# Gated-delta scan: query-times-state products issued earlier on PE, and first-visit output copies moved from the Vector engine to the Scalar engine

A Trainium2 kernel in raw Bass, reviewed for correctness before it was run.

## The reference

~~~python
import math
import jax
import jax.numpy as jnp
from jax import lax
import numpy as np
D_MODEL = 1024
BATCH = 1
SEQ = 512
DEPTH = 2
GRID_W = 64
CTX_LEN = 256
HEAD_DIM = 64
A_HEADS = 8
A_KV_HEADS = 2
B_HEADS = 8
WIN_R = 8
WIN_C = 16
C_HEADS = 4
C_DK = 128
C_DV = 128
CONV_K = 5
CHUNK = 64
Q_BLOCK = 128
D_FF = 4 * D_MODEL
N_BRANCH = 3
ROPE_BASE = 10000.0
EPS = 1e-6
A_Q = A_HEADS * HEAD_DIM
A_KV = A_KV_HEADS * HEAD_DIM
B_W = B_HEADS * HEAD_DIM
C_K = C_HEADS * C_DK
C_V = C_HEADS * C_DV
BRANCH_W = A_Q
IN_SPLITS = (A_Q, A_KV, A_KV, B_W, B_W, B_W, 2 * C_K + C_V, C_V, 2 * C_HEADS, 2 * C_HEADS, N_BRANCH * D_MODEL)
IN_OFFSETS = [int(o) for o in np.cumsum(IN_SPLITS)[:-1]]
N_IN = sum(IN_SPLITS)
F32 = jnp.float32
kernel_name = 'hybrid_dit_gqa_natten_gdelta'
def rms_norm(x, gain):
    xf = x.astype(F32)
    y = xf * lax.rsqrt(jnp.mean(xf * xf, axis=-1, keepdims=True) + EPS)
    return (y * gain.astype(F32)).astype(x.dtype)
def l2_norm(x):
    xf = x.astype(F32)
    return (xf * lax.rsqrt(jnp.sum(xf * xf, axis=-1, keepdims=True) + EPS)).astype(x.dtype)
def modulate(h, shift, scale):
    return h * (1 + scale) + shift
def heads(a, n):
    return a.reshape(*a.shape[:-1], n, a.shape[-1] // n)
def axial_rope(n_tok):
    t = jnp.arange(n_tok)
    row = (t // GRID_W).astype(F32)
    col = (t % GRID_W).astype(F32)
    axis_dim = HEAD_DIM // 2
    freqs = ROPE_BASE ** (-jnp.arange(0, axis_dim, 2, dtype=F32) / axis_dim)
    ang = jnp.concatenate([row[:, None] * freqs, col[:, None] * freqs], axis=-1)
    return jnp.cos(ang), jnp.sin(ang)
def apply_rope(x, cos, sin):
    xf = x.astype(F32).reshape(*x.shape[:-1], HEAD_DIM // 2, 2)
    x0, x1 = xf[..., 0], xf[..., 1]
    c, s = cos[:, None, :], sin[:, None, :]
    out = jnp.stack([x0 * c - x1 * s, x0 * s + x1 * c], axis=-1)
    return out.reshape(x.shape).astype(x.dtype)
def gqa_attend(q, k, v):
    s = jnp.einsum('bqhgd,bkhd->bhgqk', q, k).astype(F32) * (q.shape[-1] ** -0.5)
    p = jax.nn.softmax(s, axis=-1).astype(v.dtype)
    o = jnp.einsum('bhgqk,bkhd->bqhgd', p, v)
    return o.reshape(*o.shape[:2], -1)
def gqa_latent(q, k, v, kc, vc):
    B, S, H, dh = q.shape
    hkv = k.shape[2]
    k_all = jnp.concatenate([k, kc], axis=1)
    v_all = jnp.concatenate([v, vc], axis=1)
    qb = q.reshape(B, S // Q_BLOCK, Q_BLOCK, hkv, H // hkv, dh).swapaxes(0, 1)
    o = lax.map(lambda qi: gqa_attend(qi, k_all, v_all), qb)
    return o.swapaxes(0, 1).reshape(B, S, H * dh)
def neighbourhood_index(n_tok):
    rows = n_tok // GRID_W
    win_r = min(WIN_R, rows)
    t = jnp.arange(n_tok)
    r, col = t // GRID_W, t % GRID_W
    r0 = jnp.clip(r - win_r // 2, 0, rows - win_r)
    c0 = jnp.clip(col - WIN_C // 2, 0, GRID_W - WIN_C)
    kr = r0[:, None, None] + jnp.arange(win_r)[None, :, None]
    kcl = c0[:, None, None] + jnp.arange(WIN_C)[None, None, :]
    idx = (kr * GRID_W + kcl).reshape(n_tok, win_r * WIN_C)
    bidx = ((kr - r[:, None, None] + WIN_R - 1) * (2 * WIN_C - 1)
            + (kcl - col[:, None, None] + WIN_C - 1)).reshape(n_tok, win_r * WIN_C)
    return idx, bidx
def neighbourhood_latent(q, k, v, kc, vc, rpb):
    B, S, H, dh = q.shape
    idx, bidx = neighbourhood_index(S)
    nb = S // Q_BLOCK
    rpb_flat = rpb.reshape(H, -1)
    scale = dh ** -0.5
    def block(args):
        qi, ii, bi = args
        kg = jnp.take(k, ii, axis=1)
        vg = jnp.take(v, ii, axis=1)
        s_loc = jnp.einsum('bqhd,bqkhd->bhqk', qi, kg).astype(F32) * scale + rpb_flat[:, bi].astype(F32)[None]
        s_ctx = jnp.einsum('bqhd,bchd->bhqc', qi, kc).astype(F32) * scale
        p = jax.nn.softmax(jnp.concatenate([s_loc, s_ctx], axis=-1), axis=-1).astype(v.dtype)
        nk = ii.shape[-1]
        return (jnp.einsum('bhqk,bqkhd->bqhd', p[..., :nk], vg)
                + jnp.einsum('bhqc,bchd->bqhd', p[..., nk:], vc))
    qb = q.reshape(B, nb, Q_BLOCK, H, dh).swapaxes(0, 1)
    o = lax.map(block, (qb, idx.reshape(nb, Q_BLOCK, -1), bidx.reshape(nb, Q_BLOCK, -1)))
    return o.swapaxes(0, 1).reshape(B, S, H * dh)
def short_conv(x, w):
    y = lax.conv_general_dilated(x, w[:, None, :].astype(x.dtype), window_strides=(1,),
                                 padding=[(CONV_K // 2, CONV_K // 2)],
                                 dimension_numbers=('NWC', 'WIO', 'NWC'),
                                 feature_group_count=x.shape[-1])
    return jax.nn.silu(y)
def gdn_features(qkv, beta_raw, a_raw, conv_w, a_log, dt_bias):
    qkv = short_conv(qkv, conv_w)
    q, k, v = jnp.split(qkv, [C_K, 2 * C_K], axis=-1)
    q = l2_norm(heads(q, C_HEADS))
    k = l2_norm(heads(k, C_HEADS))
    v = heads(v, C_HEADS)
    beta = jax.nn.sigmoid(heads(beta_raw, 2).astype(F32))
    g = -jnp.exp(a_log.astype(F32)) * jax.nn.softplus(heads(a_raw, 2).astype(F32) + dt_bias.astype(F32))
    return q, k, v, beta, g
def gated_delta_chunked(q, k, v, beta, g, state0, with_output):
    B, T, H, dk = k.shape
    dv = v.shape[-1]
    n = T // CHUNK
    def chunks(a):
        a = a.astype(F32).reshape(B, n, CHUNK, H, *a.shape[3:])
        return jnp.moveaxis(a, 3, 2).swapaxes(0, 1)
    kc, vc, bc = chunks(k), chunks(v), chunks(beta)
    gc = jnp.cumsum(chunks(g), axis=-1)
    lower = jnp.tril(jnp.ones((CHUNK, CHUNK), dtype=bool))
    strict = jnp.tril(jnp.ones((CHUNK, CHUNK), dtype=bool), -1)
    decay = jnp.exp(jnp.where(lower, gc[..., :, None] - gc[..., None, :], -jnp.inf))
    kb = kc * bc[..., None]
    nil = jnp.where(strict, -jnp.einsum('nbhid,nbhjd->nbhij', kb, kc) * decay, 0.0)
    tinv = jnp.eye(CHUNK, dtype=F32) + nil
    power = nil
    for _ in range(int(math.log2(CHUNK)) - 1):
        power = power @ power
        tinv = tinv + tinv @ power
    w_v = tinv @ (vc * bc[..., None])
    k_cd = tinv @ (kb * jnp.exp(gc)[..., None])
    g_last = gc[..., -1]
    k_dec = kc * jnp.exp(g_last[..., None] - gc)[..., None]
    xs = (w_v, k_cd, k_dec, g_last)
    if with_output:
        qc = chunks(q) * (dk ** -0.5)
        xs = xs + (qc * jnp.exp(gc)[..., None], jnp.einsum('nbhid,nbhjd->nbhij', qc, kc) * decay)
    def step(state, inp):
        wv, kcd, kd, gl = inp[:4]
        v_new = wv - jnp.einsum('bhck,bhkv->bhcv', kcd, state)
        new_state = state * jnp.exp(gl)[..., None, None] + jnp.einsum('bhck,bhcv->bhkv', kd, v_new)
        if with_output:
            qd, aqk = inp[4:]
            o = jnp.einsum('bhck,bhkv->bhcv', qd, state) + jnp.einsum('bhij,bhjv->bhiv', aqk, v_new)
            return new_state, o
        return new_state, None
    state, outs = lax.scan(step, state0, xs)
    if not with_output:
        return None, state
    return outs.transpose(1, 0, 3, 2, 4).reshape(B, T, H, dv), state
def bidir_gated_delta(feat, cfeat, need_ctx):
    q, k, v, beta, g = feat
    cq, ck, cv, cbeta, cg = cfeat
    zero = jnp.zeros((k.shape[0], C_HEADS, C_DK, C_DV), F32)
    def flip(a):
        return jnp.flip(a, axis=1)
    oc_f, s_f = gated_delta_chunked(cq, ck, cv, cbeta[:, :, 0], cg[:, :, 0], zero, need_ctx)
    o_f, _ = gated_delta_chunked(q, k, v, beta[:, :, 0], g[:, :, 0], s_f, True)
    oc_r, s_r = gated_delta_chunked(flip(cq), flip(ck), flip(cv), flip(cbeta[:, :, 1]), flip(cg[:, :, 1]), zero, need_ctx)
    o_r, _ = gated_delta_chunked(flip(q), flip(k), flip(v), flip(beta[:, :, 1]), flip(g[:, :, 1]), s_r, True)
    o = o_f + flip(o_r)
    oc = oc_f + flip(oc_r) if need_ctx else None
    return o, oc
def gdn_output(o, z, o_norm):
    y = rms_norm(o, o_norm) * jax.nn.silu(heads(z, C_HEADS).astype(F32))
    return y.reshape(z.shape).astype(z.dtype)
def merge_branches(o_a, o_b, o_c, gate_raw, w_branch, w_out):
    br = jnp.einsum('btnc,ncd->btnd', jnp.stack([o_a, o_b, o_c], axis=-2), w_branch)
    gates = jax.nn.sigmoid(heads(gate_raw, N_BRANCH))
    return jnp.sum(gates * br, axis=-2) @ w_out
def sq_relu_mlp(h, w1, w2):
    return jnp.square(jax.nn.relu(h @ w1)) @ w2
def trunk_layer(x, xc, mod, mod_c, params, cos, sin, need_ctx):
    (norm_mix, w_in, q_norm_a, k_norm_a, rpb_b, conv_c, a_log_c, dt_bias_c, o_norm_c,
     w_branch, w_out, norm_ffn, w_ffn1, w_ffn2) = params
    sh_m, sc_m, gt_m, sh_f, sc_f, gt_f = jnp.split(mod, 6, axis=-1)
    csh_m, csc_m, cgt_m, csh_f, csc_f, cgt_f = jnp.split(mod_c, 6, axis=-1)
    h = modulate(rms_norm(x, norm_mix), sh_m, sc_m)
    hc = modulate(rms_norm(xc, norm_mix), csh_m, csc_m)
    (qa, ka, va, qb, kb, vb, qkv_c, z_c, beta_c, a_c, gate) = jnp.split(h @ w_in, IN_OFFSETS, axis=-1)
    (cqa, cka, cva, cqb, ckb, cvb, cqkv_c, cz_c, cbeta_c, ca_c, cgate) = jnp.split(hc @ w_in, IN_OFFSETS, axis=-1)
    qa = apply_rope(rms_norm(heads(qa, A_HEADS), q_norm_a), cos, sin)
    ka = apply_rope(rms_norm(heads(ka, A_KV_HEADS), k_norm_a), cos, sin)
    cka = rms_norm(heads(cka, A_KV_HEADS), k_norm_a)
    cva = heads(cva, A_KV_HEADS)
    o_a = gqa_latent(qa, ka, heads(va, A_KV_HEADS), cka, cva)
    ckb = heads(ckb, B_HEADS)
    cvb = heads(cvb, B_HEADS)
    o_b = neighbourhood_latent(heads(qb, B_HEADS), heads(kb, B_HEADS), heads(vb, B_HEADS), ckb, cvb, rpb_b)
    feat = gdn_features(qkv_c, beta_c, a_c, conv_c, a_log_c, dt_bias_c)
    cfeat = gdn_features(cqkv_c, cbeta_c, ca_c, conv_c, a_log_c, dt_bias_c)
    o_c, oc_c = bidir_gated_delta(feat, cfeat, need_ctx)
    o_c = gdn_output(o_c, z_c, o_norm_c)
    x = x + gt_m * merge_branches(o_a, o_b, o_c, gate, w_branch, w_out)
    x = x + gt_f * sq_relu_mlp(modulate(rms_norm(x, norm_ffn), sh_f, sc_f), w_ffn1, w_ffn2)
    if need_ctx:
        B, Lc = xc.shape[:2]
        cqa_h = rms_norm(heads(cqa, A_HEADS), q_norm_a).reshape(B, Lc, A_KV_HEADS, A_HEADS // A_KV_HEADS, HEAD_DIM)
        oc_a = gqa_attend(cqa_h, cka, cva)
        oc_b = gqa_attend(heads(cqb, B_HEADS)[:, :, :, None, :], ckb, cvb)
        oc_c = gdn_output(oc_c, cz_c, o_norm_c)
        xc = xc + cgt_m * merge_branches(oc_a, oc_b, oc_c, cgate, w_branch, w_out)
        xc = xc + cgt_f * sq_relu_mlp(modulate(rms_norm(xc, norm_ffn), csh_f, csc_f), w_ffn1, w_ffn2)
    return x, xc
def setup_inputs(seed: int = 0) -> dict:
    key = jax.random.key(seed)
    ks = jax.random.split(key, 24)
    def nrm(k, shape, scale):
        return scale * jax.random.normal(k, shape, F32)
    def gain(k, shape):
        return 1.0 + 0.02 * jax.random.normal(k, shape, F32)
    dt = jnp.exp(jax.random.uniform(ks[10], (DEPTH, 2, C_HEADS), F32, math.log(1e-3), math.log(1e-1)))
    return {
        'x': nrm(ks[0], (BATCH, SEQ, D_MODEL), 1.0),
        'c': nrm(ks[1], (BATCH, D_MODEL), 1.0),
        'ctx': nrm(ks[2], (BATCH, CTX_LEN, D_MODEL), 1.0),
        'c_ctx': nrm(ks[3], (D_MODEL,), 1.0),
        'w_mod': nrm(ks[4], (DEPTH, D_MODEL, 6 * D_MODEL), 0.5 * D_MODEL ** -0.5),
        'b_mod': nrm(ks[5], (DEPTH, 6 * D_MODEL), 0.01),
        'norm_mix': gain(ks[6], (DEPTH, D_MODEL)),
        'w_in': nrm(ks[7], (DEPTH, D_MODEL, N_IN), D_MODEL ** -0.5),
        'q_norm_a': gain(ks[8], (DEPTH, HEAD_DIM)),
        'k_norm_a': gain(ks[9], (DEPTH, HEAD_DIM)),
        'rpb_b': nrm(ks[11], (DEPTH, B_HEADS, 2 * WIN_R - 1, 2 * WIN_C - 1), 0.1),
        'conv_c': nrm(ks[12], (DEPTH, CONV_K, 2 * C_K + C_V), CONV_K ** -0.5),
        'a_log_c': jnp.log(jax.random.uniform(ks[13], (DEPTH, 2, C_HEADS), F32, 1.0, 16.0)),
        'dt_bias_c': dt + jnp.log(-jnp.expm1(-dt)),
        'o_norm_c': gain(ks[14], (DEPTH, C_DV)),
        'w_branch': nrm(ks[15], (DEPTH, N_BRANCH, BRANCH_W, D_MODEL), BRANCH_W ** -0.5),
        'w_out': nrm(ks[16], (DEPTH, D_MODEL, D_MODEL), D_MODEL ** -0.5),
        'norm_ffn': gain(ks[17], (DEPTH, D_MODEL)),
        'w_ffn1': nrm(ks[18], (DEPTH, D_MODEL, D_FF), D_MODEL ** -0.5),
        'w_ffn2': nrm(ks[19], (DEPTH, D_FF, D_MODEL), D_FF ** -0.5),
        'norm_final': gain(ks[20], (D_MODEL,)),
    }
def reference(x, c, ctx, c_ctx, w_mod, b_mod, norm_mix, w_in, q_norm_a, k_norm_a, rpb_b, conv_c,
              a_log_c, dt_bias_c, o_norm_c, w_branch, w_out, norm_ffn, w_ffn1, w_ffn2, norm_final):
    n_tok = x.shape[1]
    cos, sin = axial_rope(n_tok)
    xc = ctx
    for l in range(DEPTH):
        mod = (jax.nn.silu(c) @ w_mod[l] + b_mod[l])[:, None, :]
        mod_c = jax.nn.silu(c_ctx) @ w_mod[l] + b_mod[l]
        params = (norm_mix[l], w_in[l], q_norm_a[l], k_norm_a[l], rpb_b[l], conv_c[l], a_log_c[l],
                  dt_bias_c[l], o_norm_c[l], w_branch[l], w_out[l], norm_ffn[l], w_ffn1[l], w_ffn2[l])
        x, xc = trunk_layer(x, xc, mod, mod_c, params, cos, sin, l < DEPTH - 1)
    return rms_norm(x, norm_final)
_drawn_inputs = setup_inputs
def setup_inputs(seed=0):
    import zlib
    import numpy as np
    out = dict(_drawn_inputs(seed))
    spreads = {}
    factors = {'b_mod': 2.698,
     'norm_mix': 8.0,
     'q_norm_a': 8.0,
     'k_norm_a': 8.0,
     'rpb_b': 23.861,
     'o_norm_c': 8.0,
     'norm_ffn': 4.414,
     'norm_final': 8.768}
    for name, (base, spread) in spreads.items():
        noise = np.random.default_rng([zlib.crc32(name.encode()), seed]).standard_normal(out[name].shape)
        drawn = base * np.exp(spread * noise) if base else spread * noise
        out[name] = jnp.asarray(drawn.astype(out[name].dtype))
    for name, factor in factors.items():
        out[name] = (out[name] * factor).astype(out[name].dtype)
    return out
~~~

## The kernel before

This version passed the check below.

Parts that the change does not touch are left out, as marked.

~~~python
from contextlib import ExitStack
import numpy as np
import concourse.bass as bass
from concourse import mybir
F32 = mybir.dt.float32
F32R = mybir.dt.float32r
ALU = mybir.AluOpType
ACT = mybir.ActivationFunctionType
AX = mybir.AxisListType
P = 128
D = 1024
KC = D // P
LAT, CTX = 512, 256
TOK = LAT + CTX
TT, LT = TOK // P, LAT // P
DEPTH = 2
GRID_W, ROWS = 64, LAT // 64
HD = 64
A_H, A_KV, B_H, C_H = 8, 2, 8, 4
WIN_R, WIN_C = 8, 16
CONV = 5
FF = 4 * D
EPS = 1e-6
NEG = -1e30
SCALE = HD ** -0.5
O_QA, O_KA, O_VA, O_QB, O_KB, O_VB, O_QKV, O_Z, O_BETA, O_A, O_GATE = (
    int(v) for v in np.cumsum([0, 512, 128, 128, 512, 512, 512, 1536, 512, 8, 8]))
SLOT = KC * P
NRAW, NSPL = 3, 3
GF = 4
HALF = P // 2
ABREAST = 5
CUT = 496
LINE = 2048
C_ID, C_ONE, C_BLK, C_ROT, C_UI, C_LI, C_TRI, C_IDH, C_COS, C_SIN, C_MASK = (
    int(v) for v in np.cumsum([0, P, P, P, P, P, P, 4 * HALF, HALF, LAT, LAT]))
C_N = C_MASK + 3 * 32
R_BMOD, R_MIX, R_FFN, R_CONV, R_ONORM, R_QN, R_KN, R_FIN = 0, 48, 56, 64, 124, 125, 126, 127
def constants():
# ... lines 40 to 62 left out
    for pat, (q0, k0) in enumerate(((2, 1), (0, 0), (6, 4))):
        col = 8 * (q0 + half) + i % 8
        c0 = np.clip(col - WIN_C // 2, 0, GRID_W - WIN_C)
        kcol = np.repeat(8 * (k0 + np.arange(4)), 8) + np.tile(np.arange(8), 4)
# ... lines 67 to 69 left out
class Signal:
    def __init__(self, nc, ctx, name, book):
        self.sem = ctx.enter_context(nc.semaphore(name))
# ... lines 73 to 81 left out
def program(nc, a, out, x_store, skew, bias_rows, z_store, book):
    book["final"] = book.get("final", False)
    with ExitStack() as ctx:
        def sb(name, shape):
            return ctx.enter_context(nc.sbuf_tensor(name, shape, F32))
# ... lines 87 to 109 left out
        hh, hl = (ctx.enter_context(nc.sbuf_tensor(n, [P, KC, TOK], F32R)) for n in ("hh", "hl"))
# ... lines 111 to 121 left out
        R = sb("R", [P, RN])
# ... lines 123 to 129 left out
        PS = [ctx.enter_context(nc.psum_tensor(f"ps{i}", [P, 1024], F32)) for i in range(4)]
# ... lines 131 to 176 left out
                "B": [r(S0 + at, 2, 512) for at in (3584, 17152)]}
        probT = {"A": r(S0 + 16128, 2, TT, P), "B": r(S0 + 16128, 2, 4, P)}
        ebias = r(S0, 4, 3, 256)
        eraw = r(S0 + 3072, 2, 8, 32)
        mT = r(S0, KC, TOK)
        mh, ml = (nc.alloc_sbuf_tensor_at(n, [P, KC, TOK], F32R, offset=r_at + 4 * o) for n, o in (("mh", 0), ("ml", S0)))
        gsig = r(S0 + 6144, 2, TOK)
        prow = sb("prow", [P, P])
        mrow = sb("mrow", [P, P])
        orec = mrow
        tiles = ([4, 5, 0, 1, 2, 3], [5, 4, 3, 2, 1, 0])
        masks = {k: cst[:, C_TRI + HALF * n:C_TRI + HALF * n + HALF] for n, k in enumerate(("UI", "LI", "US", "LS"))}
        ident_half = cst[:, C_IDH:C_IDH + HALF]
        NG = FF // P // GF
        b_steps = (((0,), (1, 2)), ((3,), (4,)), ((5,), (6, 7)), ((8,), (9,)), ((10,), (11,)))
        b_splits = ((2, 3, 4), (5, 6), (7, 8, 9), (10, 11), ())
        later_mods = ([(0, cb) for cb in range(4, 12)] + [(1, cb) for cb in range(4)], [(1, cb) for cb in range(4, 12)])
        mod_points = ([(-1, 2), (-1, 4)] + [(s, x) for s in range(TT - 1) for x in range(2)],
                      [(-1, 3)] + [(s, x) for s in range(TT - 1) for x in range(1 + s % 2)])
        mod_steps = [dict(zip(points, blocks)) for points, blocks in zip(mod_points, later_mods)]
        m_cum, m_strict, m_aq = ("UI", "LI"), ("LS", "US"), ("UI", "LI")
        def want_out(l, t):
            return l == 0 or t < LT
        def square_home(k):
            return sq_n[:, k // 6, :] if k in (0, 6) else ht[:, k % 3, :]
        def conv_cols(l, j):
            return TOK if l == 0 or j >= 4 else LAT
        def flat(v):
            return v.rearrange("p a b -> p (a b)")
        def over_heads(v):
            return v.unsqueeze(1).to_broadcast([P, C_H, HALF])
        def along(v, n=P):
            return v.unsqueeze(2).to_broadcast([v.shape[0], v.shape[1], n])
        def power(d, i):
            one, two = (pbuf[d], tbuf[d]), (p2buf[d], t2buf[d])
            if i == 0:
                return abuf[d], atbuf[d], *two
            return (*one, *two) if i % 2 == 0 else (*two, *one)
        ps_full = [ctx.enter_context(nc.semaphore(f"ps_full{i}")) for i in range(4)]
        ps_free = [ctx.enter_context(nc.semaphore(f"ps_free{i}")) for i in range(4)]
        w_full = [ctx.enter_context(nc.semaphore(f"w_full{i}")) for i in range(NRAW)]
        params_in, cond_in, consts_in = sig("params_in"), sig("cond_in"), sig("consts_in")
        spilled, x_back = sig("spilled"), sig("x_back")
# ... lines 220 to 348 left out
        def _(pe):
# ... lines 350 to 573 left out
            for l in range(DEPTH):
# ... lines 575 to 660 left out
                for s in range(TT):
                    more, out_wanted = s + 1 < TT, want_out(l, tiles[0][s])
                    xs, aqs, qds = xbuf[s % 2], aqbuf[s % 2], qdbuf[s % 3]
                    for d in range(2):
                        pe.wait_ge(*pool_done.at("kbe", l, s, d))
                        pe.wait_ge(*read("X", l, s, 4))
                        ps = take(pe, "kcd", l, s, d)
                        for h in range(C_H):
                            for c, lo in enumerate((0, HALF)):
                                c0 = 512 * c + h * HALF
                                last = mm(ps[:, c0:c0 + HALF], kbuf[d][lo:lo + HALF, h, :], xs[d][lo:lo + HALF, h, :],
                                          start=True, stop=True)
                        last.then_inc(*filled("kcd", l, s, d))
                    if more and want_out(l, tiles[0][s + 1]):
                        delta_queries(l, s + 1)
                    if more:
                        delta_turned(l, s + 1)
                    for c in range(2):
                        n = 2 * s + c
                        S = state[:, n % 2, :, :]
                        rows = [slice(HALF * cc, HALF * cc + HALF) for cc in (c, 1 - c)]
                        chunk = (c, 1 - c)
                        ps = take(pe, "vn", l, n)
                        new = [ps[rows[d], 512 * d:512 * d + 512] for d in range(2)]
                        for d in range(2):
                            pe.wait_ge(*pool_done.at("vb", l, s, d))
                        for h in range(C_H):
                            for d in range(2):
                                mm(new[d][:, h * P:h * P + P], xs[d][rows[d], h, :], vbbuf[d][rows[d], h, :],
                                   start=(h == 0), stop=False)
                        for d in range(2):
                            pe.wait_ge(*read("kcd", l, s, d))
                            pe.wait_ge(*(read_first("so", l, n - 1, d) if n else dve_done.at("S0", l)))
                        for h in range(C_H):
                            for d in range(2):
                                ins = mm(new[d][:, h * P:h * P + P], cdbuf[d][:, chunk[d], h, :], S[:, 4 * d + h, :],
                                         start=False, stop=(h == C_H - 1))
                        ins.then_inc(*filled("vn", l, n))
                        if more and c:
                            inverse_products(l, s + 1, 1)
                        if more:
                            power_products(l, s + 1, 2 * c)
                        so = [take(pe, "so", l, n, d) for d in range(2)]
                        o = [so[d][rows[d], 512:1024] for d in range(2)]
                        pe.wait_ge(*read("vn", l, n))
                        for d in range(2):
                            pe.wait_ge(*pool_done.at("kd", l, s, d))
                        for h in range(C_H):
                            for d in range(2):
                                ins = mm(so[d][:, h * P:h * P + P], kbuf[d][rows[d], h, :], vnbuf[d][rows[d], h, :],
                                         start=True, stop=True)
                                if h == C_H - 1:
                                    ins.then_inc(*(pe_done.mark("S", l, n, d, 0) if out_wanted else filled("so", l, n, d)))
                        if out_wanted:
                            for d in range(2):
                                pe.wait_ge(*pool_done.at("qd", l, s, d))
                            for h in range(C_H):
                                for d in range(2):
                                    mm(o[d][:, h * P:h * P + P], qds[d][:, chunk[d], h, :], S[:, 4 * d + h, :],
                                       start=(h == 0), stop=False)
                        if more:
                            inverse_products(l, s + 1, 2 * c)
                        if out_wanted:
                            for d in range(2):
                                pe.wait_ge(*pool_done.at("AQ", l, s, d))
                            for h in range(C_H):
                                for d in range(2):
                                    ins = mm(o[d][:, h * P:h * P + P], aqs[d][rows[d], h, :], vnbuf[d][rows[d], h, :],
                                             start=False, stop=(h == C_H - 1))
                                    if h == C_H - 1:
                                        ins.then_inc(*filled("so", l, n, d))
                        if c == 0:
                            modulations(l, s, 0)
                        if more:
                            power_products(l, s + 1, 2 * c + 1)
                        if c == 0 and s + 2 < TT:
                            for d in range(2):
                                delta_decays(l, s + 2, d)
                    if s + 2 < TT:
                        delta_keys(l, s + 2)
                    if more:
                        inverse_products(l, s + 1, 3)
                        power_products(l, s + 1, 4)
                    modulations(l, s, 1)
                    if more:
                        inverse_products(l, s + 1, 4)
                modulations(l, "end")
# ... lines 748 to 750 left out
                for t in range(TT if l == 0 else LT):
                    pe.wait_ge(*dve_done.at("onrm", l))
                    ps = take(pe, "oT", l, t)
                    for h in range(C_H):
                        last = tr(ps[:, h * P:h * P + P], Otok[:, t, h * P:h * P + P], ident)
                    last.then_inc(*filled("oT", l, t))
                pe.wait_ge(*read("oT", l, (TT if l == 0 else LT) - 1))
# ... lines 758 to 762 left out
                for j in range(5):
# ... lines 764 to 772 left out
                    ps = take(pe, "rot", l, j)
                    mm(ps[:, 0:LAT], rot, qk[:, j, 0:LAT], start=True, stop=True).then_inc(*filled("rot", l, j))
                    for x in b_steps[j][1]:
                        b_project(l, x)
# ... lines 777 to 832 left out
            pe.wait_ge(*act_done.at("sq", DEPTH, "fin", KC - 1))
            token_sums(sums, square_home(KC - 1), False, True).then_inc(*filled("ssf"))
            turn_final(ps, 0, (KC - 1,)).then_inc(*filled("fin", 0))
            for t in range(1, LT):
# ... lines 837 to 881 left out
        def _(sp):
# ... lines 883 to 888 left out
            for n, (l, name, i, kn, pieces, _) in enumerate(slots):
# ... lines 890 to 900 left out
                if (name, i) == ("qa", 0):
                    sp.wait_ge(*full("so", l, 2 * TT - 3, 1))
                if n >= NRAW:
                    before = slots[n - NRAW][:3]
# ... lines 905 to 921 left out
        def _(act):
            A = nc.scalar.activation
# ... lines 924 to 931 left out
            def norm(l, which, ntok, first=0):
# ... lines 933 to 940 left out
                if l == 0 and which == "mix":
                    act.wait_ge(*full("ss", l, which))
                    A(rs_n[:, 0:ntok], pair("ss", l, which)[:, 0:ntok], ACT.Copy).then_inc(*free("ss", l, which))
                else:
                    act.wait_ge(*pe_done.at("ss", l, which))
# ... lines 946 to 952 left out
                for k in range(KC):
# ... lines 954 to 958 left out
                    else:
# ... lines 960 to 963 left out
                        act.wait_ge(*act_done.at("aff", l, which, k))
                        A(hh[:, k, 0:ntok], ht[:, k % 3, 0:ntok], ACT.Copy).then_inc(*act_done.mark("hhi", l, which, k))
            def final_gain(k):
                act.wait_ge(*read("params", DEPTH))
                act.wait_ge(*read("ff2", DEPTH - 1, NG - 1, k))
                A(fin_T[:, k, :], xT[:, k, 0:LAT], ACT.Copy, scale=pcols[:, 0, k:k + 1]).then_inc(*act_done.mark("fin", k))
            sent = [0]
            def high(l, name, i=0, ahead=2, cap=None):
                last = where[l, name, i][2] + ahead
                last = min(last, len(order) - 1 if cap is None else where[cap][2])
                while sent[0] <= last:
# ... lines 975 to 978 left out
                    if n >= NSPL:
                        act.wait_ge(*full(*book.get(("last",) + order[n - NSPL], ("x", 0))))
                    A(slot_view(wh, n % NSPL, *slot), w, ACT.Copy).then_inc(*act_done.mark("whi", *slot))
                    sent[0] += 1
            for t in range(TT):
# ... lines 984 to 997 left out
            for l in range(DEPTH):
# ... lines 999 to 1017 left out
                for p in range(15):
                    if p < 12:
# ... lines 1020 to 1025 left out
                        if conv_cols(l, j) == LAT:
                            A(craw[:, j % 2, 2:2 + LAT], ps[:, 0:LAT], ACT.Copy).then_inc(*free("c", l, j))
                        else:
                            A(craw[:, j % 2, 2:2 + LAT], ps[:, 0:LAT], ACT.Copy).then_inc(*free("c", l, j, by=1))
                            A(craw[:, j % 2, LAT + 6:TOK + 6], ps[:, LAT:TOK], ACT.Copy).then_inc(*free("c", l, j, by=1))
                    if 1 <= p < 13:
                        j = c_order[p - 1]
# ... lines 1033 to 1040 left out
                    if p == 1:
                        act.wait_ge(*full("baT", l))
                        A(baT[0:16, :], landed(TOK, "baT", l)[0:16, :], ACT.Copy).then_inc(*free("baT", l))
                    if p == 2:
                        decays(l)
# ... lines 1046 to 1055 left out
                    if p >= 3 and c_order[p - 3] < 8:
                        j = c_order[p - 3]
                        act.wait_ge(*full("css", l, j))
                        if j not in (4, 5):
                            act.wait_ge(*full("csp", l, c_order[c_order.index(j) - 2] if j > 5 or j in (2, 3) else 6 + j))
                        n = conv_cols(l, j) // 4
                        A(crr[:, j % 2, 0:n], pair("css", l, j)[:, 0:n], ACT.Sqrt, bias=eps[:, 0:1])\
# ... lines 1063 to 1085 left out
                def delta_queries(l, s):
# ... lines 1087 to 1089 left out
                    for d in range(2):
                        if s >= 2:
                            act.wait_ge(*full("so", l, 2 * s - 3, d))
                        A(flat(aqbuf[s % 2][d]), pair("Q", l, s)[:, 512 * d:512 * d + 256], ACT.Copy)\
                            .then_inc(*free("Q", l, s, by=1))
# ... lines 1095 to 1099 left out
                def power_copies(l, s, i):
                    for d in range(2):
                        act.wait_ge(*full("pw", l, s, d, i))
                        A(flat(power(d, i)[2]), pair("pw", l, s, d, i)[:, 0:256], ACT.Copy)\
                            .then_inc(*free("pw", l, s, d, i, by=1 if i < 4 else 2))
                for d in range(2):
# ... lines 1106 to 1108 left out
                delta_turned(l, 0)
                if want_out(l, tiles[0][0]):
                    delta_queries(l, 0)
                for i in range(5):
# ... lines 1113 to 1118 left out
                for s in range(TT):
                    more = s + 1 < TT
                    for d in range(2):
                        act.wait_ge(*full("kcd", l, s, d))
                        A(cdbuf[d].rearrange("p c h n -> p c (h n)"),
                          pair("kcd", l, s, d)[:, :].rearrange("p (c n) -> p c n", c=2)[:, :, 0:256], ACT.Copy, scale=-1.0)\
                            .then_inc(*free("kcd", l, s, d))
                    if more and want_out(l, tiles[0][s + 1]):
                        delta_queries(l, s + 1)
                    if more:
                        delta_turned(l, s + 1)
                    for c in range(2):
                        for d in range(2):
                            n, lo = 2 * s + c, 64 * (c if d == 0 else 1 - c)
                            act.wait_ge(*full("vn", l, n))
                            A(flat(vnbuf[d])[lo:lo + 64, :], pair("vn", l, n)[lo:lo + 64, 512 * d:512 * d + 512], ACT.Copy)\
                                .then_inc(*free("vn", l, n, by=1))
                            if not more and 2 * c + d:
                                high(l, "qa", 2 * c + d - 1, ahead=0)
                        if c and s + 2 < TT:
                            for d in range(2):
                                delta_weights(l, s + 2, d)
                        if more:
                            power_copies(l, s + 1, 2 * c)
                            power_copies(l, s + 1, 2 * c + 1)
                        if c == 0 and s + 2 < TT:
                            for d in range(2):
                                query_decays(l, s + 2, d)
                    if more:
                        power_copies(l, s + 1, 4)
                for j in range(5):
                    n = TOK if j >= 4 else nt
                    high(l, *(("qa", j) if j < 4 else ("ka", 0)))
                    act.wait_ge(*full("qk", l, j))
                    A(qk[:, j, 0:n], landed(n, "qk", l, j), ACT.Copy).then_inc(*free("qk", l, j))
                    if j == 1:
                        act.wait_ge(*dve_done.at("oss", l))
                        A(small[:, 0:24], small[:, 0:24], ACT.Sqrt, scale=1.0 / P, bias=eps[:, 0:1])\
                            .then_inc(*act_done.mark("ors", l))
                high(l, "va")
                act.wait_ge(*full("vaT", l))
                A(vraw[:, 0, :], landed(TOK, "vaT", l), ACT.Copy).then_inc(*free("vaT", l))
                act.wait_ge(*full("va", l))
                A(flat(va), pair("va", l)[:, 0:TOK], ACT.Copy).then_inc(*free("va", l))
                act.wait_ge(*read("va", l))
                def head_square(l, j):
# ... lines 1165 to 1200 left out
                def branch_high(l, n, k):
                    A(ohi[n][:, k, 0:nt], (oA, oB, oC)[n][:, k, 0:nt], ACT.Copy).then_inc(*act_done.mark("ohi", l, n, k))
                def merged_high(l, k):
                    act.wait_ge(*dve_done.at("merge", l, 16 + k))
                    A(mh[:, k, 0:nt], mT[:, k, 0:nt], ACT.Copy).then_inc(*act_done.mark("mhi", l, k))
                act.wait_ge(*dve_done.at("o", l, len(att_pairs(l)) - 1))
                for k in range(4):
# ... lines 1208 to 1228 left out
                for j in range(FF // P):
# ... lines 1230 to 1237 left out
                    act.wait_ge(*dve_done.at("fsq", l, j))
                    A(fh[:, j // GF % 2, j % GF, 0:nt], f, ACT.Copy).then_inc(*act_done.mark("fhi", l, j))
                    if j % GF == GF - 1 and j >= GF:
                        for i in range(4):
# ... lines 1242 to 1264 left out
        def _(dve):
            V = nc.vector
# ... lines 1267 to 1367 left out
            def norm_gain(l, w):
                dve.wait_ge(*read("modT", l, 6 * w + 3))
                V.scalar_tensor_tensor(out=gains[:, l, w, :, :], in0=modcs[:, l, 24 * w + 8:24 * w + 16, :], scalar=1.0,
                                       in1=along(pcols[:, l, R_MIX + 8 * w:R_MIX + 8 * w + 8], 2),
                                       op0=ALU.add, op1=ALU.mult).then_inc(*dve_done.mark("gain", l, w))
            V.memset(eps[:, 0:1], EPS)
            V.memset(eps[:, 1:2], HD * EPS).then_inc(*dve_done.mark("eps"))
            V.memset(ccol[:, :, :], 0.0).then_inc(*dve_done.mark("ccol0"))
            for l in range(DEPTH):
# ... lines 1377 to 1395 left out
                def decays(l):
# ... lines 1397 to 1404 left out
                    dve.wait_ge(*act_done.at("expa", l))
                    V.tensor_scalar(gtmp[:, :, :], gtmp[:, :, :], 1.0, None, ALU.add).then_inc(*dve_done.mark("1+e", l))
                    dve.wait_ge(*act_done.at("lna", l))
                    V.scalar_tensor_tensor(out=gt[:, :, :], in0=gt[:, :, :], scalar=0.0, in1=gtmp[:, :, :],
                                           op0=ALU.max, op1=ALU.add).then_inc(*dve_done.mark("sp", l))
                    dve.wait_ge(*act_done.at("expA", l))
                    dve.wait_ge(*dve_done.at("sp", l))
# ... lines 1412 to 1425 left out
                for p in range(15):
# ... lines 1427 to 1432 left out
                    if p < 12:
# ... lines 1434 to 1437 left out
                        W = conv_cols(l, j) if conv_cols(l, j) == LAT else TOK + 4
                        for q in range(CONV):
# ... lines 1440 to 1442 left out
                            else:
                                dve.wait_ge(*dve_done.at("tap", l, j, q - 1))
                                ins = V.scalar_tensor_tensor(out=cacc[:, j % 2, 0:W], in0=craw[:, j % 2, q:q + W],
                                                             scalar=tap, in1=cacc[:, j % 2, 0:W], op0=ALU.mult, op1=ALU.add)
                            ins.then_inc(*dve_done.mark(*(("tap", l, j, q) if q < CONV - 1 else ("conv", l, j))))
                    if p == 2:
                        decays(l)
                    if p == 4 and l == 0:
                        params(1)
                    if p >= 3 and c_order[p - 3] < 8:
                        j = c_order[p - 3]
                        n = conv_cols(l, j) // 4
                        dve.wait_ge(*read("css", l, j))
                        V.reciprocal(crr[:, j % 2, 0:n], crr[:, j % 2, 0:n]).then_inc(*dve_done.mark("crr", l, j))
                    for name, dst, m in (("ktok", ktok, p - 5), ("vtok", vtok, p - 6)):
                        if 0 <= m < 4:
                            dve.wait_ge(*full(name, l, m))
                            V.tensor_copy(dst[:, :, m * P:m * P + P],
                                          pair(name, l, m)[:, 0:TOK].rearrange("p (t n) -> p t n", t=TT))\
                                .then_inc(*free(name, l, m))
                head_scaled(c_order[11])
                dve.wait_ge(*read("gc", l))
                V.tensor_tensor(gtmp[:, :, :], gcs[:, :, 8:16], gcs[:, :, 0:8], ALU.subtract)\
                    .then_inc(*dve_done.mark("gdiff", l))
                dve.wait_ge(*act_done.at("gex0", l))
                V.tensor_tensor(gex[:, :, 0, :], gex[:, :, 0, :], bg[:, :, 0:8], ALU.mult)\
                    .then_inc(*dve_done.mark("gb", l))
                seen = set()
                def delta_decays(l, s, d):
                    dve.wait_ge(*full("bc", l, s, d))
                    if s:
                        dve.wait_ge(*pool_done.at("QW" if want_out(l, tiles[0][s - 1]) else "WM", l, s - 1, d))
                    for c, lo in enumerate((0, HALF)):
                        row = slice(lo, lo + HALF)
                        ins = V.tensor_tensor(wbuf[d][row], pair("bc", l, s, d)[row, 512 * c:512 * c + 256]
                                              .rearrange("p (h n) -> p h n", h=C_H),
                                              along(gcs[row, tiles[d][s], 4 * d:4 * d + 4], HALF), ALU.subtract)
                    ins.then_inc(*free("bc", l, s, d, by=1))
                def delta_keys(l, s, d):
                    dve.wait_ge(*full("G", l, s))
                    dve.wait_ge(*pool_done.at("WM", l, s, d))
                    V.tensor_tensor(flat(abuf[d]), pair("G", l, s)[:, 512 * d:512 * d + 256], flat(abuf[d]), ALU.mult)\
                        .then_inc(*free("G", l, s, by=1))
                def delta_turned(l, s, d):
                    dve.wait_ge(*read("AT", l, s))
                    if s >= 2:
                        dve.wait_ge(*full("vn", l, 2 * s - 3))
                    V.tensor_tensor(xbuf[s % 2][d], atbuf[d], over_heads(ident_half), ALU.add)\
                        .then_inc(*dve_done.mark("X0", l, s, d))
                def turned_copies(l, s, i):
# ... lines 1493 to 1496 left out
                def inverse_sums(l, s, i):
                    for d in range(2):
                        dve.wait_ge(*(full("X", l, s, i) if d else pe_done.at("X", l, s, i)))
                        x = flat(xbuf[s % 2][d])
                        V.tensor_tensor(x, pair("X", l, s, i)[:, 512 * d:512 * d + 256], x, ALU.add)\
                            .then_inc(*free("X", l, s, i, by=1))
                turned = [None]
# ... lines 1504 to 1529 left out
                for s in range(TT):
                    more, out_wanted = s + 1 < TT, want_out(l, tiles[0][s])
                    if more:
                        for d in range(2):
                            delta_turned(l, s + 1, d)
                    for c in range(2):
                        n = 2 * s + c
                        if more and c:
                            inverse_sums(l, s + 1, 1)
                        if more:
                            turned_copies(l, s + 1, 2 * c)
                        for d in range(2):
                            dve.wait_ge(*(pe_done.at("S", l, n, d, 0) if out_wanted else full("so", l, n, d)))
                            dve.wait_ge(*pool_done.at("Sdec", l, n, d))
                            S1 = state[:, (n + 1) % 2, 4 * d:4 * d + 4, :].rearrange("p a b -> p (a b)")
                            V.tensor_tensor(S1, pair("so", l, n, d)[:, 0:512], S1, ALU.add)\
                                .then_inc(*free("so", l, n, d, by=1 if out_wanted else 2))
                        if more:
                            inverse_sums(l, s + 1, 2 * c)
                        for d in range(2):
                            t, cc = tiles[d][s], (c if d == 0 else 1 - c)
                            if out_wanted:
                                lo = 64 * cc
                                o, new = Otok[lo:lo + 64, t, :], pair("so", l, n, d)[lo:lo + 64, 512:1024]
                                dve.wait_ge(*full("so", l, n, d))
                                if (t, cc) in seen:
                                    V.tensor_tensor(o, new, o, ALU.add).then_inc(*free("so", l, n, d, by=1))
                                else:
                                    V.tensor_copy(o, new).then_inc(*free("so", l, n, d, by=1))
                                seen.add((t, cc))
                        if c == 0:
                            modulations(l, s, 0)
                        if more:
                            turned_copies(l, s + 1, 2 * c + 1)
                        if c == 0 and s + 2 < TT:
                            for d in range(2):
                                delta_decays(l, s + 2, d)
                    if s + 2 < TT:
                        delta_keys(l, s + 2, 0)
                    if more:
                        inverse_sums(l, s + 1, 3)
                    if s + 2 < TT:
                        delta_keys(l, s + 2, 1)
                    modulations(l, s, 1)
                    if more:
                        inverse_sums(l, s + 1, 4)
                modulations(l, "end")
                for ll, w in (((0, 1), (1, 0)), ((1, 1),))[l]:
                    norm_gain(ll, w)
                to = TT if l == 0 else LT
                dve.wait_ge(*pool_done.at("osq", l))
                V.tensor_reduce(small[:, 0:4 * to], osq[:, 0:to, :].rearrange("p t (h n) -> p (t h) n", h=C_H), AX.X,
                                ALU.add).then_inc(*dve_done.mark("oss", l))
                dve.wait_ge(*act_done.at("ors", l))
                V.reciprocal(small[:, 32:32 + 4 * to], small[:, 0:4 * to]).then_inc(*dve_done.mark("orr", l))
                dve.wait_ge(*dve_done.at("orr", l))
                ov = Otok[:, 0:to, :].rearrange("p t (h n) -> p (t h) n", h=C_H)
                V.tensor_tensor(ov, ov, along(small[:, 32:32 + 4 * to]), ALU.mult).then_inc(*dve_done.mark("onrm", l))
                for t in range(to):
# ... lines 1589 to 1591 left out
                    V.scalar_tensor_tensor(out=oC[:, :, t * P:t * P + P],
                                           in0=pair("oT", l, t)[:, 0:512].rearrange("p (h n) -> p h n", h=C_H),
                                           scalar=pcol[:, R_ONORM:R_ONORM + 1], in1=siluz[:, :, t * P:t * P + P],
                                           op0=ALU.mult, op1=ALU.mult).then_inc(*free("oT", l, t))
# ... lines 1596 to 1630 left out
                for x in range(24):
# ... lines 1632 to 1639 left out
                    if n:
                        V.tensor_tensor(acc, acc, g, ALU.add).then_inc(*dve_done.mark("merge", l, x))
                    else:
                        V.memset(small[:, 63:64], 0.0).then_inc(*dve_done.mark("merge", l, x))
# ... lines 1644 to 1646 left out
                def residual(key, j, gate):
                    dve.wait_ge(*full(*key))
                    sp_ = spans(nt)
                    for t0, t1, c in sp_:
                        V.scalar_tensor_tensor(out=xT[:, j, t0:t1], in0=landed(nt, *key)[:, t0:t1],
                                               scalar=modc[:, gate + j, c:c + 1], in1=xT[:, j, t0:t1],
                                               op0=ALU.mult, op1=ALU.add).then_inc(*free(*key, by=2 // len(sp_)))
                dve.wait_ge(*x_back.at(l))
                for j in range(KC):
# ... lines 1656 to 1689 left out
        def _(pool):
            G = nc.gpsimd
# ... lines 1692 to 1724 left out
            for l in range(DEPTH):
# ... lines 1726 to 1774 left out
                def query_decays(l, s, d):
                    t = tiles[d][s]
                    pool.wait_ge(*read("bc", l, s, d))
                    G.tensor_tensor(qdbuf[s % 3][d], qT[:, :, t * P:t * P + P].rearrange("p h (c n) -> p c h n", c=2),
                                    qdbuf[s % 3][d], ALU.mult).then_inc(*pool_done.mark("qd", l, s, d))
                def delta_queries(l, s, d):
                    pool.wait_ge(*read("Q", l, s))
# ... lines 1782 to 1788 left out
                def delta_keys(l, s, d):
# ... lines 1790 to 1799 left out
                    if s:
                        pool.wait_ge(*(pe_done.at("S", l, 2 * s - 1, d, 0) if want_out(l, tiles[0][s - 1])
                                       else full("so", l, 2 * s - 1, d)))
                    G.tensor_tensor(kbuf[d], ktok[:, t, :].rearrange("p (h n) -> p h n", h=C_H),
                                    along(gex[:, t, 0, 4 * d:4 * d + 4]), ALU.mult)\
                        .then_inc(*pool_done.mark("kbe", l, s, d))
                def state_decay(l, s, c):
                    for d in range(2):
                        t, cc, n = tiles[d][s], (c if d == 0 else 1 - c), 2 * s + c
                        if n:
                            pool.wait_ge(*full("so", l, n - 1, d))
                        else:
                            pool.wait_ge(*act_done.at("gex2", l))
                        pool.wait_ge(*(read_first("so", l, n - 1, d) if n else dve_done.at("S0", l)))
                        G.tensor_tensor(state[:, (n + 1) % 2, 4 * d:4 * d + 4, :], state[:, n % 2, 4 * d:4 * d + 4, :],
                                        along(gex[:, t, 2 + cc, 4 * d:4 * d + 4]), ALU.mult)\
# ... lines 1816 to 1856 left out
                for d in range(2):
                    pool.wait_ge(*full("so", l, 2 * TT - 1, d))
                pool.dma_start(siluz[:, :, 0:nt], z_store[:, :, 0:nt]).then_inc(*z_back.mark(l, by=16))
                to = TT if l == 0 else LT
                for d in range(2):
                    pool.wait_ge(*read("so", l, 2 * TT - 1, d))
                G.tensor_tensor(osq[:, 0:to, :], Otok[:, 0:to, :], Otok[:, 0:to, :], ALU.mult)\
                    .then_inc(*pool_done.mark("osq", l))
# ... lines 1865 to 1932 left out
_INS = ["x", "c", "ctx", "c_ctx", "w_mod", "b_mod", "norm_mix", "w_in", "q_norm_a", "k_norm_a", "rpb_b", "conv_c",
        "a_log_c", "dt_bias_c", "o_norm_c", "w_branch", "w_out", "norm_ffn", "w_ffn1", "w_ffn2", "norm_final"]
def build(nc, arrays, book):
    a = {k: nc.dram_tensor(f"in_{k}", v.shape, F32, kind="ExternalInput").ap() for k, v in arrays.items()}
    out = nc.dram_tensor("out_0", (1, LAT, D), F32, kind="ExternalOutput").ap()
    x_store = nc.dram_tensor("x_store", (P, KC * TOK), F32, kind="Internal").ap()
    skew = nc.dram_tensor("skew", (DEPTH, B_H, 8, 2 * WIN_R - 1, 24), F32, kind="Internal").ap()
    z_store = nc.dram_tensor("z_store", (P, 4, TOK), F32, kind="Internal").ap()
    bias_rows = nc.dram_tensor("bias_rows", (DEPTH, B_H, 64, 8, 24), F32, kind="Internal").ap()
# ... lines 1942 to 1955 left out
~~~

## The change

The change shortens the serial chain of the chunked delta scan. PE issues the query-times-state products as soon as the "so" tiles are taken, before it waits for the evacuated `vn`, since they need only the old state. The first output written for each token tile is a plain copy and moves to ACT, so DVE keeps only the state sums and the second-visit additions. A static `first_visit` table replaces the `seen` set, and DVE waits for the ACT copy before it adds the second direction.

~~~diff
--- before.py
+++ after.py
@@ -194,8 +194,9 @@
         mod_points = ([(-1, 2), (-1, 4)] + [(s, x) for s in range(TT - 1) for x in range(2)],
                       [(-1, 3)] + [(s, x) for s in range(TT - 1) for x in range(1 + s % 2)])
         mod_steps = [dict(zip(points, blocks)) for points, blocks in zip(mod_points, later_mods)]
         m_cum, m_strict, m_aq = ("UI", "LI"), ("LS", "US"), ("UI", "LI")
+        first_visit = [[(tiles[d].index(t) < tiles[1 - d].index(t)) for t in tiles[d]] for d in range(2)]
         def want_out(l, t):
             return l == 0 or t < LT
         def square_home(k):
             return sq_n[:, k // 6, :] if k in (0, 6) else ht[:, k % 3, :]
@@ -701,8 +702,15 @@
                         if more:
                             power_products(l, s + 1, 2 * c)
                         so = [take(pe, "so", l, n, d) for d in range(2)]
                         o = [so[d][rows[d], 512:1024] for d in range(2)]
+                        if out_wanted:
+                            for d in range(2):
+                                pe.wait_ge(*pool_done.at("qd", l, s, d))
+                            for h in range(C_H):
+                                for d in range(2):
+                                    mm(o[d][:, h * P:h * P + P], qds[d][:, chunk[d], h, :], S[:, 4 * d + h, :],
+                                       start=(h == 0), stop=False)
                         pe.wait_ge(*read("vn", l, n))
                         for d in range(2):
                             pe.wait_ge(*pool_done.at("kd", l, s, d))
                         for h in range(C_H):
@@ -710,15 +718,8 @@
                                 ins = mm(so[d][:, h * P:h * P + P], kbuf[d][rows[d], h, :], vnbuf[d][rows[d], h, :],
                                          start=True, stop=True)
                                 if h == C_H - 1:
                                     ins.then_inc(*(pe_done.mark("S", l, n, d, 0) if out_wanted else filled("so", l, n, d)))
-                        if out_wanted:
-                            for d in range(2):
-                                pe.wait_ge(*pool_done.at("qd", l, s, d))
-                            for h in range(C_H):
-                                for d in range(2):
-                                    mm(o[d][:, h * P:h * P + P], qds[d][:, chunk[d], h, :], S[:, 4 * d + h, :],
-                                       start=(h == 0), stop=False)
                         if more:
                             inverse_products(l, s + 1, 2 * c)
                         if out_wanted:
                             for d in range(2):
@@ -1139,8 +1140,15 @@
                             for d in range(2):
                                 delta_weights(l, s + 2, d)
                         if more:
                             power_copies(l, s + 1, 2 * c)
+                        for d in range(2):
+                            if want_out(l, tiles[0][s]) and first_visit[d][s]:
+                                lo = 64 * (c if d == 0 else 1 - c)
+                                act.wait_ge(*full("so", l, n, d))
+                                A(Otok[lo:lo + 64, tiles[d][s], :], pair("so", l, n, d)[lo:lo + 64, 512:1024], ACT.Copy)\
+                                    .then_inc(*free("so", l, n, d, by=1))
+                        if more:
                             power_copies(l, s + 1, 2 * c + 1)
                         if c == 0 and s + 2 < TT:
                             for d in range(2):
                                 query_decays(l, s + 2, d)
@@ -1466,9 +1474,8 @@
                     .then_inc(*dve_done.mark("gdiff", l))
                 dve.wait_ge(*act_done.at("gex0", l))
                 V.tensor_tensor(gex[:, :, 0, :], gex[:, :, 0, :], bg[:, :, 0:8], ALU.mult)\
                     .then_inc(*dve_done.mark("gb", l))
-                seen = set()
                 def delta_decays(l, s, d):
                     dve.wait_ge(*full("bc", l, s, d))
                     if s:
                         dve.wait_ge(*pool_done.at("QW" if want_out(l, tiles[0][s - 1]) else "WM", l, s - 1, d))
@@ -1547,17 +1554,15 @@
                         if more:
                             inverse_sums(l, s + 1, 2 * c)
                         for d in range(2):
                             t, cc = tiles[d][s], (c if d == 0 else 1 - c)
-                            if out_wanted:
+                            if out_wanted and not first_visit[d][s]:
                                 lo = 64 * cc
                                 o, new = Otok[lo:lo + 64, t, :], pair("so", l, n, d)[lo:lo + 64, 512:1024]
+                                s1 = tiles[1 - d].index(t)
                                 dve.wait_ge(*full("so", l, n, d))
-                                if (t, cc) in seen:
-                                    V.tensor_tensor(o, new, o, ALU.add).then_inc(*free("so", l, n, d, by=1))
-                                else:
-                                    V.tensor_copy(o, new).then_inc(*free("so", l, n, d, by=1))
-                                seen.add((t, cc))
+                                dve.wait_ge(*read("so", l, 2 * s1 + (cc if d else 1 - cc), 1 - d))
+                                V.tensor_tensor(o, new, o, ALU.add).then_inc(*free("so", l, n, d, by=1))
                         if c == 0:
                             modulations(l, s, 0)
                         if more:
                             turned_copies(l, s + 1, 2 * c + 1)
~~~

## The check

The check is the build for the chip, then a run in the instruction-level simulator with its race detector on. The run must end, and the outputs must be finite and agree with the reference within bounds. The ways it can end:

A. it passes
B. a data race: two accesses to the same memory (SBUF, PSUM or DRAM) that nothing orders, a PSUM bank conflict among them
C. a semaphore race: a wait that different increments can meet, or an increment or clear that is not ordered with a wait and can change what the wait sees
D. deadlock or hang: instructions wait on each other for ever, whether the build finds the cycle, the simulator stops, or the run times out
E. NaN or inf turns up in an output or on the way
F. wrong values: finite, but they differ from the reference by more than the check allows
G. a read of memory that was never written or still holds another tile's data, or an access out of bounds
H. the build refuses the kernel: no space, an operand or instruction that the hardware rules do not allow, or a check of the builder such as low-precision accumulation
I. the chip stops the program with an error

## The review, before the run

**Table and coverage.** `tiles` is [4,5,0,1,2,3] and [5,4,3,2,1,0]. `first_visit` is therefore true for both directions at s = 0, 2, 3 and false for both at s = 1, 4, 5, with no ties. In layer 1, s = 0 and 1 are not wanted on either engine. Each (tile, chunk) is copied once by ACT and added once by DVE.

The new wait index `2 * s1 + (cc if d else 1 - cc)` is right. For d=1 the other direction has c = cc; for d=0 it has c = 1 - cc.

**Free counts.** A "so" tile still gets two units. These are DVE 1 + ACT 1 on a first visit, DVE 1 + DVE 1 on a second, and DVE 2 when no output is wanted. `take` and `read`, which should need the full count, stay sound.

**PSUM.** `so[d]` spans two banks, with the state product in 0:512 and the output in 512:1024.
- The moved group opens with `start=(h == 0)` in the second bank. The state products that now fall between use `start=True` in the first bank, so they clear no bits of the open group.
- ACT reads the second bank while DVE reads the first, so they do not collide.

**Early query products.** They read `S`, already guarded before the `vn` products, and `qds`, guarded by `pool_done.at("qd", ...)`. Pool rewrites that state half only after `full("so", l, n - 1, d)`, which still follows these products.

**Otok.** ACT's write follows `full("so")`, which PE issues after the previous layer's transposes. `osq` follows DVE's additions, and those now wait for ACT. Both are ordered.

**Deadlock.** ACT waits for "so" after `power_copies(2c)` and before `power_copies(2c+1)`. PE fills "so" between the matching products, and the visible code shows no cycle. The Pool body is only partly visible.

**Least trusted place: `read_first("so", ...)`.** PE's next `vn` waits `read_first("so", l, n - 1, d)` before it reads `S`. `state_decay` on Pool uses the same wait before it reads that half. Its definition is not shown, but there are only four `ps_free` semaphores, one per PSUM slot. The natural value for use k (from 0) of a slot is 2k + 1, one unit short of the full 2k + 2.

Before the change, both units came from DVE in program order: the state sum first, then the Otok write. So 2k + 1 meant that the state sum was done.

On first visits the two units now come from different engines:
- DVE: `V.tensor_tensor(S1, ..., ALU.add)` then `free("so", ..., by=1)`, after `pe_done "S"` and `pool_done "Sdec"`.
- ACT: the Otok copy then `free("so", ..., by=1)`, after `full("so", l, n, d)`.

For the wait to stay valid, ACT's unit must follow DVE's. Between the "S" mark and `filled("so")`, PE runs `inverse_products(l, s + 1, 2 * c)` and waits for `AQ` from Pool. The DVE results that product should need are those of `delta_turned`, `turned_copies(2c)` and, for c=1, `inverse_sums(1)`. All of these stand before the state sum in DVE's order. `inverse_sums(2c)`, which stands after it, is not needed yet. Nothing visible in the path to `full("so")` waits for the state sum or for `Sdec`.

Example: l=0, s=0, c=0, n=0, d=1. DVE may still be on the d=0 sum when ACT copies d=1 and raises the slot to 2k + 1. Pool's `state_decay` may then pass and read `state[:, 1, 4:8, :]` before DVE has added to it. Usual timing probably puts DVE first, so values may come out right. The wait can still be met by either of two unordered increments, which a race detector should report. The memory consequence is an unordered DVE write against Pool's reads of `state`.

A safe form would give the state sum its own signal for both waits, or make ACT wait for that sum before it frees.

**Numerics.** An fp32 `ACT.Copy` replaces an fp32 copy, and the accumulation order inside the output is unchanged.

Chances: A 0.15, B 0.15, C 0.61, D 0.04, E 0.01, F 0.02, G 0.01, H 0.01, I 0.00.

Forecast: C

## The result

The version failed with a semaphore race.

~~~text
SemaphoreRace: Pool (I-29877) waits for semaphore $105 ps_free1 >= 47, which can be met by DVE (I-26201) (incremented it to 47) and also by Activation (I-22411) (incremented it to 48): on hardware the wait may pass after either.
~~~

## The repair

A later version passed the same check. Against the failing version:

~~~diff
--- before.py
+++ after.py
@@ -1139,18 +1139,19 @@
                         if c and s + 2 < TT:
                             for d in range(2):
                                 delta_weights(l, s + 2, d)
                         if more:
                             power_copies(l, s + 1, 2 * c)
                         for d in range(2):
                             if want_out(l, tiles[0][s]) and first_visit[d][s]:
                                 lo = 64 * (c if d == 0 else 1 - c)
                                 act.wait_ge(*full("so", l, n, d))
+                                act.wait_ge(*read_first("so", l, n, d))
                                 A(Otok[lo:lo + 64, tiles[d][s], :], pair("so", l, n, d)[lo:lo + 64, 512:1024], ACT.Copy)\
                                     .then_inc(*free("so", l, n, d, by=1))
                         if more:
                             power_copies(l, s + 1, 2 * c + 1)
                         if c == 0 and s + 2 < TT:
                             for d in range(2):
                                 query_decays(l, s + 2, d)
                     if more:
                         power_copies(l, s + 1, 4)
~~~

## Why

**The fault.** On a first visit, the change splits the two units that free a "so" tile between two engines. A wait that counts only the first of those units is left as it was.

Before the change, DVE gave both units in program order. It gave one with the state sum, `V.tensor_tensor(S1, pair("so", l, n, d)[:, 0:512], S1, ALU.add)`, and one later with the `Otok` write. So the first unit always meant that the state sum was finished. Two printed places rely on that:
- PE waits `read_first("so", l, n - 1, d)` before its `vn` products read `S`.
- Pool waits the same in `state_decay`, before it multiplies `state[:, n % 2, 4 * d:4 * d + 4, :]`.

After the change, the `Otok` copy of a first visit runs on ACT. It waits only for `full("so", l, n, d)` and then raises the same semaphore with `free("so", l, n, d, by=1)`. DVE's sum waits for `pe_done.at("S", l, n, d, 0)` and `pool_done.at("Sdec", l, n, d)`. No printed line puts ACT's unit after DVE's.

**The arithmetic.** The definition of `read_first` is not printed. The visible `by=` values suggest two units per use of a PSUM slot. On that count, 23 uses of slot 1 bring `ps_free1` to 46, the first unit of the next use brings 47 and the second brings 48. An odd target such as 47 is a wait for the first unit only, which fits `state_decay`.

In the run, DVE raised the semaphore to 47 and ACT to 48, which is the intended order. The checker objects because nothing enforces it. If ACT came first, it would bring the 47 and Pool would pass with the state sum still outstanding. Pool's other wait, `full("so", l, n - 1, d)`, does not help: PE raises it, and no printed line makes it follow DVE's state sum.

Second visits are not affected, since both units still come from DVE in order. Tiles without output are not affected either, since DVE gives both units in one increment (`by=1 if out_wanted else 2`).

**The repair.** The one added line is `act.wait_ge(*read_first("so", l, n, d))`, before the ACT copy. ACT's own unit for this use comes after that wait, so only DVE's unit can meet it. ACT's unit is then always the second.

The waits of Pool and PE can again be met only by DVE's state sum. That restores the memory order on `state` as well as the semaphore order, so it is a cure and not a silencing. The passing run also shows that the extra wait closes no cycle. The price is that ACT's copy now follows DVE's sum of the same tile; no timing is shown.

**Lines with no part in it.** The repair leaves the following as they were, and the check passes:
- the earlier query-times-state products on PE;
- the `first_visit` table;
- DVE's new `read("so", ..., 1 - d)` wait before the second-visit addition.

**Not settled.** The message names one Pool wait. Whether PE's `read_first` wait would also have been reported is not shown, because helper bodies that might order it further are left out. The layer, step and direction of the reported wait cannot be counted from the printed lines.

## On a chip

Yes, it could do harm: if ACT's unit arrives first, Pool, and PE unless some unprinted wait holds it, may read the state half before DVE has added the new term, which would give wrong values without an error. This rests on the code and on the Trainium skill's architecture overview, which says that the engines run in parallel and are ordered only by semaphores; no chip run is shown.

## The review in hindsight

The review named the cause and the right letter. The deciding step was to stop at `read_first("so", ...)` and ask what its count meant: "both units came from DVE in program order", while on first visits "the two units now come from different engines". It inferred a target of 2k + 1 without seeing the definition, and the 47 in the message fits.

It also traced the path from the "S" mark to `filled("so")` and found nothing visible that waits for the state sum, so the printed lines gave no indirect ordering. Its judgement that usual timing puts DVE first matches the reported 47 for DVE and 48 for ACT. One of its two suggested remedies, to make ACT wait for the sum before it frees, is what the repair does. Its n=0 example is an illustration; the message does not confirm that trip.

## What to carry to other kernels

When work moves to another engine, list every wait on each semaphore that the moved instruction raises, not only the waits for the full count. A wait on a partial count of equal units says which work is done only while the increments come in a fixed order; two units from DVE's own instructions, as before the change, have that order, and units from two engines lack it unless something orders them. Either make the second engine wait for the first unit before it adds its own, as the repair here did, or look for another explicit ordering. That a simulated run happens to increment in the intended order is no evidence that the order is enforced.
